# A change to a kernel

A Trainium2 kernel in raw Bass. Each change is traced through the code before it is run; then its result is given, and at the end why.

## The inputs

From the reference program:

~~~python
D_MODEL = 1024
BATCH = 1
SEQ = 256
DEPTH = 1
MOBA_HEADS = 8
MOBA_HEAD_DIM = 64
MOBA_BLOCK = 256
MOBA_TOPK = 3
MOBA_Q_CHUNK = 64
RG_WIDTH = D_MODEL
RG_BLOCKS = 16
RG_BLOCK_DIM = RG_WIDTH // RG_BLOCKS
RG_CONV = 4
RG_C = 8.0
RG_A_MIN = 0.9
RG_A_MAX = 0.999
DIFF_HEADS = 4
DIFF_HEAD_DIM = 64
DIFF_Q_BLOCK = 128
D_FF = 2816
FFN_CONV = 3
N_BRANCHES = 3
RMS_EPS = 1e-6
MOBA_WIDTH = MOBA_HEADS * MOBA_HEAD_DIM
DIFF_QK_WIDTH = DIFF_HEADS * 2 * DIFF_HEAD_DIM
DIFF_V_WIDTH = DIFF_HEADS * 2 * DIFF_HEAD_DIM
IN_WIDTHS = (MOBA_WIDTH, MOBA_WIDTH, MOBA_WIDTH, DIFF_QK_WIDTH, DIFF_QK_WIDTH, DIFF_V_WIDTH, RG_WIDTH, RG_WIDTH, N_BRANCHES * D_MODEL)
IN_COLS = sum(IN_WIDTHS)
_first_inputs = first_inputs
_narrow_inputs = first_inputs
DEPTH_2 = 2
POOL_WINDOWS = (2, 4, 8, 16)
N_POOL_GROUPS = 4
POOL_GROUP_DIM = D_MODEL // 16
POOL_WIDTH = N_POOL_GROUPS * POOL_GROUP_DIM
HEAD_DIM = 64
N_Q_HEADS = D_MODEL // 128
N_KV_HEADS = 2
GROUP = N_Q_HEADS // N_KV_HEADS
def setup_inputs(seed=0):
    out = dict(first_inputs(seed))
    for name, value in second_inputs(seed + 1).items():
        if name != "x":
            out[name + "_2"] = value
    return out
def setup_inputs(seed=0):
    import zlib
    import numpy as np
    out = dict(_drawn_inputs(seed))
    spreads = {}
    factors = {'pool_scale_2': 3.643, 'attn_sinks_2': 8.0}
    for name, (base, spread) in spreads.items():
        noise = np.random.default_rng([zlib.crc32(name.encode()), seed]).standard_normal(out[name].shape)
        drawn = base * np.exp(spread * noise) if base else spread * noise
        out[name] = jnp.asarray(drawn.astype(out[name].dtype))
    for name, factor in factors.items():
        out[name] = (out[name] * factor).astype(out[name].dtype)
    return out
~~~

## The kernel

This version passes the check below. Parts that the changes do not touch are left out, as marked.

~~~python
import math
from contextlib import ExitStack
import numpy as np
import concourse.bass as bass
from concourse import mybir
P = 128
S = 256
DM = 1024
KT = DM // P
HD = 64
FF = 2816
FT = FF // P
UPT = 2 * FT
NQT = S // P
LAYERS2 = 2
MOBA_H, DIFF_H = 8, 4
ALPHA = (2 * LAYERS2) ** 0.25
# ... lines 18 to 20 left out
RING = 3
WIN1, MERGE1 = 64, 16
WIN2, MERGE2 = 38, 8
DOWN_PARTS = (8, 7, 7)
DOWN = KT * len(DOWN_PARTS)
def unit_table():
# ... lines 27 to 37 left out
    phase("up1", "w_up1", UPT, (8,))
    phase("down1", "w_down1", KT, DOWN_PARTS)
    for l in range(LAYERS2):
        phase(f"win2{l}", f"w_win2{l}", WIN2, (8,))
        phase(f"merge2{l}", f"w_merge2{l}", KT, (8,))
        phase(f"wout2{l}", f"w_out2{l}", KT, (8,))
        phase(f"up2{l}", f"w_up2{l}", UPT, (8,))
        phase(f"down2{l}", f"w_down2{l}", KT, DOWN_PARTS)
    return units, start
UNITS, START = unit_table()
FFNS = ("1", "20", "21")
COLS = {}
def _columns():
    at = 0
    for name, n in [("norm_mix_g", KT), ("b_gate", 3 * KT), ("rg_conv", 5 * KT), ("rg_b_a", KT), ("rg_b_x", KT),
                    ("rg_lambda", KT), ("subln_g", 1), ("norm_ffn_g", KT), ("ffn_1", 4 * UPT), ("final_g", KT)]:
        COLS[name] = at
        at += n
    for l in range(LAYERS2):
        for name, n in [("pool_scale", 2), ("conv", 6), ("ln1_g", KT), ("ln1_b", KT), ("ffn_2", 3 * UPT),
# ... lines 58 to 63 left out
CONST = {"ident": 0, "swap": P, "alibi": 2 * P, "slide": 5 * P, "count": 8 * P, "freq": 8 * P + 2 * S}
NCONST = CONST["freq"] + 1
def constants():
# ... lines 67 to 74 left out
    for g, w in enumerate((2, 4, 8, 16)):
        col = CONST["count"] + (g // 2) * S
# ... lines 77 to 86 left out
def schedule():
# ... lines 88 to 90 left out
    b = START["win1"]
# ... lines 92 to 116 left out
    for l in range(LAYERS2):
        b = START[f"win2{l}"]
# ... lines 119 to 131 left out
    b = START["win1"]
    for i, name in enumerate(("prepare_scalars", "prepare_turns", "prepare_angles", "prepare_sines", "prepare_series",
# ... lines 134 to 140 left out
def build(nc, args, out):
# ... lines 142 to 144 left out
    with ctx:
# ... lines 146 to 149 left out
        raw = sb("raw", [P, RING, 8 * P])
        whi = sb("whi", [P, RING, 8 * P], r32)
        wlo = sb("wlo", [P, RING, 8 * P], r32)
        sb("line_x", [P, 112])
        xhi = sb("xhi", [P, KT, S], r32)
        xlo = sb("xlo", [P, KT, S], r32)
# ... lines 156 to 159 left out
        poolw = sb("poolw", [P, 2 * LAYERS2, P])
        const = sb("const", [P, NCONST])
        ones = sb("ones", [P, P])
# ... lines 163 to 171 left out
        acc = sb("acc", [P, 2, S])
# ... lines 173 to 181 left out
        dev = sb("dev", [P, KT, S])
# ... lines 183 to 205 left out
        bank = [ctx.enter_context(nc.psum_tensor(f"bank{i}", [P, 512], f32)) for i in range(8)]
        unit_bank = bank[0:3]
        ps_score, ps_turn, ps_out, ps_stat, ps_misc = bank[3:8]
        square_sums, dev_sums, shift_sum = ps_misc[:, 0:2], ps_score[:, 0:2], ps_stat[:, 0:S]
        spread_inverse, spread_mean = ps_out[:, 0:S], ps_turn[:, 0:S]
# ... lines 211 to 213 left out
        arrived = [sem(f"arrived{i}") for i in range(RING)]
        split_hi, split_lo = sem("split_hi"), sem("split_lo")
        unit_done = sem("unit_done")
        ones_set = sem("ones_set")
# ... lines 218 to 223 left out
        squared, dve_squared, summed, rooted, inverted, spread = (
            sem(n) for n in ("squared", "dve_squared", "summed", "rooted", "inverted", "spread"))
        normed_dve, normed_act, x_hi, x_lo, x_lo_pool = (sem(n) for n in ("normed_dve", "normed_act", "x_hi", "x_lo", "x_lo_pool"))
        res_new = sem("res_new")
        shift_ready, centred, dev_squared, scaled = (sem(n) for n in ("shift_ready", "centred", "dev_squared", "scaled"))
        added_q, added_d = sem("added_q"), sem("added_d")
# ... lines 230 to 245 left out
        def wait(eng, s, base, it=0, per=0):
            if isinstance(it, int):
# ... lines 248 to 251 left out
        def repeat(eng, name, count, per, body, peel_first=False):
            rounds = count // per
            lo, hi = (1 if peel_first else 0), rounds - 1
            n0 = START[name]
# ... lines 256 to 261 left out
            for i in range(hi * per, count):
# ... lines 263 to 281 left out
        def tile(ten, t, it=0, per=0):
            return ten[:, t:t + 1, :] if isinstance(it, int) else ten[:, bass.ds(it * per + t, 1), :]
        def tap(cols, width, k, i, it):
            a = COLS[cols] + width * i + k
            return vec[:, a:a + 1] if isinstance(it, int) else vec[:, bass.ds(it * (6 * width) + a, 1)]
# ... lines 287 to 293 left out
        FREE, RESULT, counts = [], {}, {}
        def results(name, n, s):
            RESULT.setdefault(name, len(FREE))
            for _ in range(n):
                counts[s.name] = counts.get(s.name, 0) + 1
                FREE.append((s, counts[s.name]))
# ... lines 300 to 304 left out
        results("up1", UPT, conv_done)
        results("down1", KT, res_new)
        for l in range(LAYERS2):
            results(f"win2{l}", WIN2, copied)
            results(f"merge2{l}", MERGE2, branch_read)
            results(f"wout2{l}", KT, res_new)
            results(f"up2{l}", UPT, conv_done)
            results(f"down2{l}", KT, res_new)
        def bank_of(r):
            return unit_bank[r % 3]
        def down_bank(name, t):
            return unit_bank[(RESULT[name] + t % 2) % 3]
        def copies_before(l):
            return 7 * KT + WIN2 * l
        BRANCH_BASE = {0: 0, KT: MERGE1, 2 * KT: MERGE1 + MERGE2}
        def branch_bank(r, which, t):
            return unit_bank[r % 3][:, which * S:(which + 1) * S] if which < 2 else (ps_stat, ps_misc)[t % 2][:, S:2 * S]
        def branch_part(base, t, branch):
            if branch == 0:
                return merged_tile(base, t)
            return tmp[:, 2 * (t % 2) + branch - 1, :]
        def merged_tile(base, t):
            return u1[:, XR + t, :] if base == 0 else u2[:, 42 + t % 2, :]
        def gate_tile(l, branch, t):
            return u1[:, GATE1 + branch * KT + t, :] if l is None else u2[:, GATE2 + branch * KT + t, :]
        NORMS = ("mix", "ffn", "final", "ln10", "ln20", "ln11", "ln21")
# ... lines 331 to 337 stand in the diff
        DVE_MOVES = 3
        NORMED, LOW, tally = {}, {}, {}
        def tell(s):
            tally[s.name] = tally.get(s.name, 0) + 1
            return s, tally[s.name]
        def dve_affine(which, t):
            return which not in LNI or (t in (2, 5) if which == NORMS[-1] else t % 2 == 1)
        for n in NORMS:
            for t in range(KT):
                NORMED[n, t] = tell(normed_dve if dve_affine(n, t) else normed_act)
                LOW[n, t] = tell(x_lo_pool if t in POOL_LOW else x_lo)
        def square_place(t, it):
            return as_tile(tmp[:, t % (4 if isinstance(it, int) else 2), :])
        @block.sync
        def _(sp):
# ... lines 353 to 356 left out
            def load(n, it=0, per=0):
                array, t, first, blocks = UNITS[n]
                wait(sp, split_lo, n - RING + 1, it, per)
                tiles = per // len(DOWN_PARTS) if array.startswith("w_down") else per
                src = args[array][t:t + 1] if isinstance(it, int) else args[array][bass.ds(it * tiles + t, 1)]
                sp.dma_start(raw[:, n % RING, 0:blocks * P], src[:, :, first * P:(first + blocks) * P].rearrange(
                    "o p n -> (o p) n")).then_inc(arrived[n % RING], 16)
            def loads(name, count, per):
                repeat(sp, name, count, per, lambda n, i, it: load(n, it, per))
            for n in range(RING):
# ... lines 367 to 371 left out
            for n in range(RING, WIN1 + MERGE1):
                load(n)
            loads("wout1", KT, 3)
            loads("up1", UPT, 6)
            loads("down1", DOWN, 6)
            for l in range(LAYERS2):
                for n in range(START[f"win2{l}"], START[f"merge2{l}"]):
# ... lines 379 to 381 left out
                loads(f"up2{l}", UPT, 6)
                loads(f"down2{l}", DOWN, 6)
# ... lines 384 to 388 left out
        def _(pool):
            count = [0]
            def link(ins):
                count[0] += 1
                ins.then_inc(pool_chain, 1)
                pool.wait_ge(pool_chain, count[0])
            pool.memset(ones[:], 1.0).then_inc(ones_set, 1)
            def step_scores(j):
                slope = head(j)[5]
                if slope is None:
# ... lines 399 to 403 left out
            def step_pool_sums(l):
# ... lines 405 to 412 left out
                for g, (src, t) in enumerate(((pads[0:64, 1, 0, 16:16 + S], 0), (pads[64:128, 2, 0, 16:16 + S], 0),
                                              (pads[0:64, 3, 1, 16:16 + S], 1), (s16, 1))):
                    lo = 64 * (g % 2)
                    rc = const[lo:lo + 64, CONST["count"] + t * S:CONST["count"] + (t + 1) * S]
                    dst = u2[lo:lo + 64, 39 + t, :]
                    link(pool.tensor_tensor(dst, src, rc, ALU.mult))
# ... lines 419 to 436 left out
            def ffn(f, name):
# ... lines 438 to 441 left out
                def body(n, i, it):
# ... lines 443 to 449 left out
                    if t or not isinstance(it, int):
                        low(t - 1, it)
                repeat(pool, name, UPT, 6, body, peel_first=True)
# ... lines 453 to 462 left out
                        else:
                            link(ins)
            def add_tile(t, sums, one, other, done, base):
                if t == 1:
                    pool.tensor_tensor(acc[:, sums, :], other, one, ALU.add).then_inc(done, 1)
                elif t > 1:
                    pool.wait_ge(done, base + t - 1)
                    pool.tensor_tensor(acc[:, sums, :], acc[:, sums, :], one, ALU.add).then_inc(done, 1)
            def low_parts(which, src):
                for t in POOL_LOW:
                    pool.wait_ge(*NORMED[which, t])
                    pool.wait_ge(x_hi, XHI[which] + t + 1)
# ... lines 475 to 484 stand in the diff
                for t in range(KT - 1):
                    pool.wait_ge(centred, KT * i + t + 1)
                    add_tile(t, 1, dev[:, t, :], dev[:, 0, :], added_d, (KT - 2) * i)
                    pool.wait_ge(dev_squared, KT * i + t + 1)
                    ring = 2 if which[:3] == "ln2" and t < 4 else 4
                    add_tile(t, 0, tmp[:, t % ring, :], tmp[:, 0, :], added_q, ACCQ[which])
                pool.wait_ge(mean_copied, i + 1)
                for t in range(DVE_MOVES, KT):
# ... lines 493 to 499 stand in the diff
            merge(0, 2)
            add_squares("ffn")
            low_parts("ffn", dev)
            ffn(0, "up1")
            add_squares("final")
            low_parts("final", x)
            for l in range(LAYERS2):
                for n in range(START[f"win2{l}"], START[f"merge2{l}"]):
                    steps(n)
                merge(KT * (1 + l), 1)
                layer_norm(f"ln1{l}")
                low_parts(f"ln1{l}", x)
                ffn(1 + l, f"up2{l}")
                layer_norm(f"ln2{l}")
                if l < LAYERS2 - 1:
                    low_parts(f"ln2{l}", x)
        @block.scalar
        def _(act):
            def hi_part(n, it=0, per=0):
                if n >= len(UNITS):
                    return
                blocks = UNITS[n][3]
                wait(act, arrived[n % RING], 16 * (n // RING + 1), it, 16 * per // RING)
                wait(act, unit_done, n - RING + 1, it, per)
                act.activation(whi[:, n % RING, 0:blocks * P], raw[:, n % RING, 0:blocks * P], ACT.Copy).then_inc(split_hi, 1)
            def norm_root(which, eps):
# ... lines 526 to 528 left out
                else:
                    act.wait_ge(summed, SUM[which])
                    src, scale = square_sums, 1.0 / DM
# ... lines 532 to 542 left out
            def norm_affine(which, last):
                g, b = which[:3] + "_g" + which[3], which[:3] + "_b" + which[3]
                for t in range(KT):
                    if dve_affine(which, t):
                        if not last:
                            act.wait_ge(*NORMED[which, t])
                            act.activation(xhi[:, t, :], x[:, t, :], ACT.Copy).then_inc(x_hi, 1)
                        continue
                    act.wait_ge(scaled, KT * LNI[which] + t + 1)
                    if not last:
                        act.activation(xhi[:, t, :], dev[:, t, :], ACT.Identity, scale=col(g, t), bias=col(b, t)).then_inc(x_hi, 1)
                    act.activation(x[:, t, :], dev[:, t, :], ACT.Identity, scale=col(g, t), bias=col(b, t)).then_inc(normed_act, 1)
            def norm_hi(which, src):
                for t in range(KT):
                    act.wait_ge(*NORMED[which, t])
                    act.activation(xhi[:, t, :], src[:, t, :], ACT.Copy).then_inc(x_hi, 1)
            act.wait_ge(prep, 1)
            load_sqrt()
            for t in range(0, KT, 2):
                act.wait_ge(load_x[t // 2], 16)
                act.activation(dev[:, t, :], x[:, t, :], ACT.Square).then_inc(squared, 1)
            norm_root("mix", RMS_EPS)
            hi_part(0)
            norm_hi("mix", dev)
            hi_part(1)
            hi_part(2)
# ... lines 569 to 583 left out
            def step_scores(j):
                act.wait_ge(logits, j + 1)
                s = j % 4
                for q, (a, b) in enumerate(((0, P), (P, 3 * P))):
# ... lines 588 to 656 left out
            def steps(n, last):
# ... lines 658 to 661 left out
                if n < last:
                    hi_part(n + 3)
# ... lines 664 to 666 left out
            for n in range(WIN1):
                act.wait_ge(unit_done, n + 1)
                ps = bank_of(n)[:, 0:S]
# ... lines 670 to 679 left out
            def merge(first, per_tile, base):
                for t in range(KT + 1):
                    if t < KT:
                        for u in range(per_tile):
                            hi_part(first + per_tile * t + u + 2)
# ... lines 685 to 688 left out
                    act.activation(xhi[:, t, :], merged_tile(base, t), ACT.Copy, scale=0.5).then_inc(m_hi, 1)
            merge(START["merge1"], 2, 0)
            def square(which, t, it=0):
                if which not in LNI:
                    wait(act, res_new, RES[which] + t + 1, it, 2)
                    act.activation(tile(dev, t, it, 2), tile(x, t, it, 2), ACT.Square).then_inc(squared, 1)
                    return
                wait(act, centred, KT * LNI[which] + t + 1, it, 2)
                if not isinstance(it, int):
                    wait(act, added_q, ACCQ[which] + t - 1, it, 2)
                elif t >= 4:
                    act.wait_ge(added_q, ACCQ[which] + t - 2)
                act.activation(square_place(t, it), tile(dev, t, it, 2), ACT.Square).then_inc(dev_squared, 1)
            def wout(first, which):
                for t in range(KT):
                    hi_part(first + t + 2)
                    if t == 0:
                        load_sqrt()
                    if which in LNI:
                        due = [] if t < 3 else [0, 1] if t == 3 else [t - 2] if t < KT - 1 else [KT - 3, KT - 2]
                    else:
                        due = [t - 1] if t else []
                    for u in due:
                        square(which, u)
# ... lines 713 to 719 stand in the diff
                repeat(act, name, DOWN, 6, body, peel_first=True)
                square(which, KT - 2)
                square(which, KT - 1)
            def ffn(f, name, cols, silu):
                def high(t, it=0):
# ... lines 725 to 731 stand in the diff
                    ps, dst = bank_of(RESULT[name] + i)[:, 0:S], (ugate, uval)[i % 2][:, r, :]
                    if silu:
                        act.activation(dst, ps, ACT.Copy, scale=tap(cols, 3, 2, i, it)).then_inc(conv_start, 1)
                    else:
                        act.activation(dst, ps, ACT.Identity, scale=tap(cols, 4, 2, i, it), bias=tap(cols, 4, 3, i, it)) \
                            .then_inc(conv_start, 1)
                    if i % 2:
                        wait(act, conv_done, KT + 2 * p + 1, it, 6)
                        act.activation(ugate[:, r, :], ugate[:, r, :], ACT.Silu if silu else ACT.Gelu_apprx_tanh).then_inc(gelued, 1)
# ... lines 741 to 757 stand in the diff
                    ps = bank_of(RESULT[f"win2{l}"] + i)[:, 0:S]
                    if i < 14:
                        if i in (6, 7):
                            dst = pads[:, 0, i - 6, 16:16 + S]
                        else:
                            dst = u2[:, i, :]
                        act.activation(dst, ps, ACT.Copy).then_inc(copied, 1)
                    else:
                        act.activation(u2[:, i, :], ps, ACT.Tanh, scale=0.5).then_inc(copied, 1)
                    steps(n, first + WIN2 - 1)
# ... lines 768 to 777 stand in the diff
            def product_of(ps, slot, block, hi, lo, first, last):
                w = slice(block * P, (block + 1) * P)
                pe.matmul(ps, whi[:, slot, w], hi, start=first, stop=False)
                pe.matmul(ps, whi[:, slot, w], lo, start=False, stop=False)
                return pe.matmul(ps, wlo[:, slot, w], hi, start=False, stop=last)
            def begin(n, result, it=0, per=0, rper=0, banks=3):
                wait(pe, split_lo, n + 1, it, per)
                if result is not None and result >= banks:
# ... lines 786 to 791 stand in the diff
                    if ready is not None:
                        pe.wait_ge(*ready[k])
                    mm = product_of(ps, n % RING, k, xhi[:, k, :], xlo[:, k, :], k == 0, k == KT - 1)
                mm.then_inc(unit_done, 1)
            def lows(which):
                return [LOW[which, t] for t in range(KT)]
            def token_sums(dst, sources):
                for h in range(2):
                    for i, (src, ready, count) in enumerate(sources):
                        if h == 0:
                            pe.wait_ge(ready, count)
                        mm = pe.matmul(dst[:, h:h + 1], src[:, h * P:(h + 1) * P], ones[:, 0:1], start=(i == 0),
                                       stop=(i == len(sources) - 1))
                return mm
# ... lines 806 to 829 stand in the diff
                wait(pe, misc_read, u)
                for t in range(4):
                    mm = pe.transpose(ps_misc[:, t * P:(t + 1) * P], u1[:, (VA, VC)[which] + t, half * P:(half + 1) * P], ident)
                mm.then_inc(misc_done, 1)
            def step_turn_v2(l):
                u = MISC[("turn_v2", l)]
                pe.wait_ge(copied, copies_before(l) + 2)
                wait(pe, misc_read, u)
                for half in range(NQT):
                    mm = pe.transpose(ps_misc[:, half * P:(half + 1) * P], u2[:, V2, half * P:(half + 1) * P], ident)
                mm.then_inc(misc_done, 1)
            def step_rope(l, i):
# ... lines 842 to 846 left out
            def step_scores(j):
# ... lines 848 to 855 left out
                pe.matmul(ps_score[:, P:3 * P], u[qp:qp + HD, q, P:2 * P], u[kp:kp + HD, k, :], start=True, stop=True,
                          skip_group_check=True).then_inc(scored, 1)
            def step_weights(w):
# ... lines 859 to 861 left out
                for i in range(3):
                    mm = pe.transpose(ps_turn[:, i * P:(i + 1) * P], prob[:, s, i * P:(i + 1) * P], ident)
                mm.then_inc(turned, 1)
# ... lines 865 to 880 left out
            def step_diff_stats():
# ... lines 882 to 885 left out
                for h in range(DIFF_H):
                    ps = (ps_misc, ps_out)[h // 2][:, (h % 2) * S:(h % 2) * S + S]
                    mm = pe.matmul(ps, ones[:], u1[:, KC + h, :], start=True, stop=True, skip_group_check=True)
                    if h == 1:
                        mm.then_inc(misc_done, 1)
                mm.then_inc(diff_sum, 1)
            def step_rg_gates(t):
# ... lines 893 to 897 left out
                for g in range(2):
                    mm = pe.matmul(ps_misc[:, g * S:(g + 1) * S], rgw[:, g * KT + t, :], u1[:, XR + t, :], start=True, stop=True,
                                   skip_group_check=True)
                mm.then_inc(misc_done, 1)
            def step_pool_mix(l):
# ... lines 903 to 905 left out
                for t in range(2):
                    mm = pe.matmul(ps_misc[:, t * S:(t + 1) * S], poolw[:, 2 * l + t, :], u2[:, 39 + t, :], start=True, stop=True,
                                   skip_group_check=True)
                mm.then_inc(misc_done, 1)
# ... lines 910 to 916 left out
            def merge(first, result, units, ready):
                n, r = first, result
                for t in range(KT):
                    for parts in units:
                        begin(n, r, banks=5 - len(units[0]))
                        if t == 0:
                            for s, v in ready:
                                pe.wait_ge(s, v)
                        b = 0
                        for which, (y, blocks) in enumerate(parts):
                            ps = branch_bank(r, which, t)
                            for k in range(blocks):
                                mm = product_of(ps, n % RING, b, yhi[:, y + k, :], ylo[:, y + k, :], k == 0, k == blocks - 1)
                                b += 1
                        mm.then_inc(unit_done, 1)
                        n, r = n + 1, r + 1
            def wout(name, base, which):
                for t in range(KT):
                    r = RESULT[name] + t
                    plain(START[name] + t, r, bank_of(r)[:, 0:S], ready=[(m_lo, base + k + 1) for k in range(KT)] if t == 0 else None)
                    if t == 1 and which in LNI:
                        layer_norm_shift(which)
# ... lines 939 to 945 stand in the diff
                    t, part = i // len(DOWN_PARTS), i % len(DOWN_PARTS)
                    begin(n, RESULT[name] + t if part == 0 else None, it, 6, 2, banks=2)
                    k0 = sum(DOWN_PARTS[:part])
                    if t == 0 and isinstance(it, int):
                        pe.wait_ge(f_lo, FT * f + k0 + DOWN_PARTS[part])
                    for k in range(DOWN_PARTS[part]):
                        mm = product_of(down_bank(name, t)[:, 0:S], n % RING, k, fhi[:, k0 + k, :], flo[:, k0 + k, :],
                                        k0 + k == 0, k0 + k == FT - 1)
                    mm.then_inc(unit_done, 1)
                    if which in LNI and i == len(DOWN_PARTS) and isinstance(it, int) and it == 0:
# ... lines 956 to 962 stand in the diff
                    pe.wait_ge(load_const, 16)
                steps(n)
            merge(START["merge1"], RESULT["merge1"], [[(0, 4), (12, 4)], [(4, 8)]],
                  [(out_read, DIFF_H + MOBA_H // 2), (diff_lo, DIFF_H), (rg_lo, KT)])
            wout("wout1", 0, "ffn")
            rms("ffn")
            up("up1", "ffn")
            down("down1", 0, "final")
# ... lines 971 to 979 stand in the diff
                wout(f"wout2{l}", KT * (1 + l), f"ln1{l}")
                layer_norm(f"ln1{l}")
                up(f"up2{l}", f"ln1{l}")
                down(f"down2{l}", 1 + l, f"ln2{l}")
                layer_norm(f"ln2{l}")
        @block.vector
        def _(dve):
            count = [0]
            def link(ins):
                count[0] += 1
                ins.then_inc(dve_chain, 1)
                dve.wait_ge(dve_chain, count[0])
            def lo_part(n, it=0, per=0):
                if n >= len(UNITS):
                    return
                w = slice(0, UNITS[n][3] * P)
                wait(dve, split_hi, n + 1, it, per)
                dve.tensor_tensor(wlo[:, n % RING, w], raw[:, n % RING, w], whi[:, n % RING, w].bitcast(f32), ALU.subtract) \
                    .then_inc(split_lo, 1)
            def low(dst, src, hi, done):
                dve.tensor_tensor(dst, src, hi.bitcast(f32), ALU.subtract).then_inc(done, 1)
            def on_diagonal(i, c, done):
# ... lines 1002 to 1011 stand in the diff
                        dve.tensor_tensor(dev[:, t, :], dev[:, t, :], mean_rows, ALU.add).then_inc(recentred_dve, 1)
                dve.wait_ge(spread, SUM[which])
            def low_part(which, t, src):
                if t in POOL_LOW:
                    return
# ... lines 1017 to 1024 stand in the diff
                            .then_inc(normed_dve, 1)
                    if s >= 2:
                        low_part(which, s - 2, dst)
            def deviation(which, t, it=0):
                wait(dve, shift_ready, LNI[which] + 1)
                wait(dve, res_new, RES[which] + t + 1, it, 2)
                dve.scalar_tensor_tensor(tile(dev, t, it, 2), as_tile(shift_sum), -1.0 / P, tile(x, t, it, 2), ALU.mult, ALU.add) \
                    .then_inc(centred, 1)
            def layer_norm(which, last):
                i = LNI[which]
                dve.wait_ge(dev_summed, i + 1)
                link(dve.tensor_scalar(statistic(NMEAN), dev_sums, -1.0 / DM, None, ALU.mult))
                on_diagonal(0, NMEAN, mean_ready)
                dve.tensor_tensor(statistic(MEAN2), statistic(NMEAN), statistic(NMEAN), ALU.mult).then_inc(mean_squared, 1)
                dve.wait_ge(mean_squared, i + 1)
                dve.wait_ge(summed, SUM[which])
                dve.scalar_tensor_tensor(statistic(VAR), square_sums, 1.0 / DM, statistic(MEAN2), ALU.mult, ALU.subtract).then_inc(var_ready, 1)
                invert(which)
                g, b = which[:3] + "_g" + which[3], which[:3] + "_b" + which[3]
                for s in range(KT + 3):
                    if s < KT:
                        if s < DVE_MOVES:
                            dve.wait_ge(recentred_dve, DVE_MOVES * i + s + 1)
                        else:
                            dve.wait_ge(recentred, (KT - DVE_MOVES) * i + s - DVE_MOVES + 1)
                        dve.tensor_tensor(dev[:, s, :], dev[:, s, :], spread_inverse, ALU.mult).then_inc(scaled, 1)
                    if 1 <= s <= KT and dve_affine(which, s - 1):
                        t = s - 1
                        dve.wait_ge(scaled, KT * i + t + 1)
                        dve.tensor_scalar(x[:, t, :], dev[:, t, :], col(g, t), col(b, t), ALU.mult, ALU.add).then_inc(normed_dve, 1)
                    if s >= 3 and not last:
                        low_part(which, s - 3, x)
            dve.memset(small[:, 92:93], RMS_EPS)
            dve.memset(small[:, 93:94], LN_EPS).then_inc(prep, 1)
            for t in range(1, KT, 2):
                dve.wait_ge(load_x[t // 2], 16)
# ... lines 1061 to 1068 stand in the diff
            def step_prepare_scalars():
                for at, name, n in ((HBA, "rg_b_a", KT), (HBX, "rg_b_x", KT), (HBG, "b_gate", 3 * KT)):
                    dve.tensor_scalar(small[:, at:at + n], col(name, 0, n), 0.5, None, ALU.mult)
                dve.tensor_scalar(small[:, G08:G08 + 1], col("subln_g"), 1.0 - LAM_INIT, None, ALU.mult)
                for i in range(2):
                    link(dve.tensor_tensor_reduce(out=lamdot[:], in0=col(f"lq{i + 1}", 0, HD), in1=col(f"lk{i + 1}", 0, HD), scale=1.0,
                                                  scalar=0.0, op0=ALU.mult, op1=ALU.add, accum_out=small[:, LAMS + i:LAMS + i + 1]))
                link(dve.tensor_scalar(neg, col("rg_lambda", 0, KT), -1.0, None, ALU.mult))
                dve.tensor_tensor(small[:, SP2:SP2 + KT], neg, col("rg_lambda", 0, KT), ALU.max).then_inc(prep, 1)
            def step_prepare_turns():
                dve.wait_ge(load_pos, 16)
                dve.wait_ge(load_const, 16)
# ... lines 1081 to 1116 left out
            def step_scores(j):
# ... lines 1118 to 1120 left out
                if slope is not None:
# ... lines 1122 to 1128 left out
                for q, (a, b) in enumerate(((0, P), (P, 3 * P))):
# ... lines 1130 to 1132 left out
                if slope is not None:
# ... lines 1134 to 1219 left out
            def steps(n, last):
# ... lines 1221 to 1223 left out
                if n < last:
                    lo_part(n + 3)
# ... lines 1226 to 1228 left out
            def merge(l, first, result, units, base):
                def split(t):
                    dve.wait_ge(m_hi, base + t + 1)
                    dve.scalar_tensor_tensor(xlo[:, t, :], merged_tile(base, t), 0.5, xhi[:, t, :].bitcast(f32), ALU.mult,
                                             ALU.subtract).then_inc(m_lo, 1)
                n, r = first, result
                for t in range(KT):
                    for unit, branches in enumerate(units):
                        lo_part(n + 2)
                        dve.wait_ge(unit_done, n + 1)
# ... lines 1239 to 1241 left out
                        for which, branch in enumerate(branches):
# ... lines 1243 to 1249 left out
            def residual(name, t, n, alpha, bank, it=0, per=0, tiles=0):
                wait(dve, unit_done, n + 1, it, per)
                dve.scalar_tensor_tensor(tile(x, t, it, tiles), tile(x, t, it, tiles), alpha, as_tile(bank[:, 0:S]), ALU.mult, ALU.add) \
                    .then_inc(res_new, 1)
            def wout(name, which, alpha):
                for t in range(KT):
                    lo_part(START[name] + t + 2)
# ... lines 1257 to 1259 left out
                    residual(name, t, START[name] + t, alpha, bank_of(RESULT[name] + t))
                if which in LNI:
                    deviation(which, KT - 1)
            def up(f, name, cols, width):
                def body(n, i, it):
                    lo_part(n + 2, it, 6)
                    q = KT + UPT * f + i
                    dst = (ugate, uval)[i % 2][:, (i // 2) % 3, :]
                    ps = bank_of(RESULT[name] + i)
                    wait(dve, conv_start, q + 1, it, 6)
                    dve.scalar_tensor_tensor(dst[:, 1:], ps[:, 0:S - 1], tap(cols, width, 1, i, it), dst[:, 1:], ALU.mult, ALU.add) \
                        .then_inc(tap1, 1)
                    wait(dve, tap1, q - KT + 1, it, 6)
                    dve.scalar_tensor_tensor(dst[:, 2:], ps[:, 0:S - 2], tap(cols, width, 0, i, it), dst[:, 2:], ALU.mult, ALU.add) \
                        .then_inc(conv_done, 1)
                repeat(dve, name, UPT, 6, body, peel_first=True)
            def down(name, which, alpha):
                def body(n, i, it):
                    lo_part(n + 2, it, 6)
                    t = i // 3
                    if which in LNI and i % 3 == 0 and not (isinstance(it, int) and t < 2):
# ... lines 1281 to 1288 left out
            for n in range(WIN1):
                if 24 <= n < 32:
                    t = n - 24
                    ps, xr = bank_of(n), u1[:, XR + t, :]
# ... lines 1293 to 1299 left out
            merge(None, START["merge1"], RESULT["merge1"], [(0, 2), (1,)], 0)
            wout("wout1", "ffn", 1.0)
            rms("ffn", "norm_ffn_g", dev)
            up(0, "up1", "ffn_1", 4)
            down("down1", "final", 1.0)
            rms("final", "final_g", x)
            for l in range(LAYERS2):
                lo_part(START[f"win2{l}"] + 2)
                for n in range(START[f"win2{l}"], START[f"merge2{l}"]):
                    steps(n, START[f"merge2{l}"] - 1)
                merge(l, START[f"merge2{l}"], RESULT[f"merge2{l}"], [(0, 1, 2)], KT * (1 + l))
                wout(f"wout2{l}", f"ln1{l}", ALPHA)
                layer_norm(f"ln1{l}", False)
                up(1 + l, f"up2{l}", f"ffn_2{l}", 3)
                down(f"down2{l}", f"ln2{l}", ALPHA)
                layer_norm(f"ln2{l}", l == LAYERS2 - 1)
ROUND = 1.5 * 2.0 ** 23
def _two_pi_parts():
    parts, rest = [], 2 * math.pi
    for _ in range(4):
# ... lines 1320 to 1344 left out
def layout(g):
# ... lines 1346 to 1357 left out
    put("norm_mix_g", _cols(g["norm_mix_g"][0]))
# ... lines 1359 to 1370 left out
    for l in range(LAYERS2):
# ... lines 1372 to 1399 left out
~~~

## The check

Each version is built for the chip and then run in the instruction-level simulator with its race detector on. The run must end, and the outputs must be finite and agree with the reference within bounds. A version can fail by a data race, a semaphore race, a deadlock, NaN or inf, wrong values, a read of memory that it has not written, or a refusal by the build. The simulator fills memory that was never written with NaN and refuses most reads of bytes that still belong to an earlier tile.

## Change 1, to the kernel above

~~~diff
--- before.py
+++ after.py
@@ -331,7 +331,7 @@
         XHI = {n: KT * i for i, n in enumerate(NORMS)}
         SUM = {n: i + 1 for i, n in enumerate(NORMS)}
         SQ = {"mix": 0, "ffn": KT // 2, "final": KT // 2 + KT}
-        ACCQ = {n: (KT - 2) * i for i, n in enumerate(NORMS)}
+        ACCQ = {n: (KT - 2) * i for i, n in enumerate(NORMS[1:])}
         LNI = {"ln10": 0, "ln20": 1, "ln11": 2, "ln21": 3}
         RES = {"ffn": 0, "final": KT, "ln10": 2 * KT, "ln20": 3 * KT, "ln11": 4 * KT, "ln21": 5 * KT}
         POOL_LOW = (4, 6)
@@ -475,10 +475,7 @@
                     pool.tensor_tensor(xlo[:, t, :], src[:, t, :], xhi[:, t, :].bitcast(f32), ALU.subtract).then_inc(x_lo_pool, 1)
             def add_squares(which):
                 for t in range(KT - 1):
-                    if which == "mix":
-                        pool.wait_ge((squared, dve_squared)[t % 2], t // 2 + 1)
-                    else:
-                        pool.wait_ge(squared, SQ[which] + t + 1)
+                    pool.wait_ge(squared, SQ[which] + t + 1)
                     add_tile(t, 0, dev[:, t, :], dev[:, 0, :], added_q, ACCQ[which])
             def layer_norm(which):
                 i = LNI[which]
@@ -493,7 +490,6 @@
                     if t == KT - 1:
                         pool.wait_ge(dev_squared, KT * (i + 1))
                     pool.tensor_tensor(dev[:, t, :], dev[:, t, :], mean_rows, ALU.add).then_inc(recentred, 1)
-            add_squares("mix")
             low_parts("mix", dev)
             for n in range(WIN1):
                 steps(n)
@@ -713,7 +709,8 @@
                 square(which, KT - 1)
             def down(name, which):
                 def body(n, i, it):
-                    hi_part(n + 2, it, 6)
+                    if i or not isinstance(it, int):
+                        hi_part(n + 2, it, 6)
                     if i % 3 == 1 and not (isinstance(it, int) and i < 6):
                         square(which, i // 3 - 2, it)
                 load_sqrt()
@@ -725,7 +722,8 @@
                     wait(act, product, FT * f + t + 1, it, 3)
                     act.activation(tile(fhi, t, it, 3), tile(fprod, t % 3), ACT.Copy).then_inc(f_hi, 1)
                 def body(n, i, it):
-                    hi_part(n + 2, it, 6)
+                    if i or not isinstance(it, int):
+                        hi_part(n + 2, it, 6)
                     p, r = FT * f + i // 2, (i // 2) % 3
                     wait(act, unit_done, n + 1, it, 6)
                     wait(act, product, p - 2, it, 3)
@@ -741,17 +739,19 @@
                     elif i or not isinstance(it, int):
                         high(i // 2 - 1, it)
                 repeat(act, name, UPT, 6, body, peel_first=True)
+                hi_part(START[name] + UPT + 2)
                 high(FT - 1)
             wout(START["wout1"], "ffn")
             norm_root("ffn", RMS_EPS)
+            hi_part(START["up1"] + 2)
             norm_hi("ffn", dev)
             ffn(0, "up1", "ffn_1", False)
             down("down1", "final")
             norm_root("final", RMS_EPS)
+            hi_part(START["win20"] + 2)
             norm_hi("final", x)
             for l in range(LAYERS2):
                 first = START[f"win2{l}"]
-                hi_part(first + 2)
                 for i in range(WIN2):
                     n = first + i
                     act.wait_ge(unit_done, n + 1)
@@ -768,10 +768,13 @@
                 merge(START[f"merge2{l}"], 1, KT * (1 + l))
                 wout(START[f"wout2{l}"], f"ln1{l}")
                 norm_root(f"ln1{l}", LN_EPS)
+                hi_part(START[f"up2{l}"] + 2)
                 norm_affine(f"ln1{l}", False)
                 ffn(1 + l, f"up2{l}", f"ffn_2{l}", True)
                 down(f"down2{l}", f"ln2{l}")
                 norm_root(f"ln2{l}", LN_EPS)
+                if l < LAYERS2 - 1:
+                    hi_part(START[f"win2{l + 1}"] + 2)
                 norm_affine(f"ln2{l}", l == LAYERS2 - 1)
         @block.tensor
         def _(pe):
@@ -786,6 +789,19 @@
                     ahead = 0 if isinstance(it, int) else rper
                     done, count = FREE[result - banks + ahead]
                     wait(pe, done, count - ahead, it, rper)
+            def warm(count):
+                for _ in range(count):
+                    pe.matmul(ps_stat[:, S:S + P], ones[:], ones[:], start=True, stop=True)
+            def ramp(n, result, ready):
+                for k in range(KT):
+                    for u in range(2):
+                        if k == 0:
+                            begin(n + u, result + u)
+                        if u == 0:
+                            pe.wait_ge(*ready[k])
+                        mm = product_of(bank_of(result + u)[:, 0:S], (n + u) % RING, k, xhi[:, k, :], xlo[:, k, :], k == 0, k == KT - 1)
+                        if k == KT - 1:
+                            mm.then_inc(unit_done, 1)
             def plain(n, result, ps, it=0, per=0, rper=0, ready=None):
                 begin(n, result, it, per, rper)
                 for k in range(KT):
@@ -806,24 +822,44 @@
             def spread_out(dst, i):
                 return pe.matmul(dst, ones[:], diag[:, i, :], start=True, stop=True)
             def rms(which):
-                last = (dve_squared, KT // 2) if which == "mix" else (squared, SQ[which] + KT)
-                sources = [(acc[:, 0, :], added_q, ACCQ[which] + KT - 2), (dev[:, KT - 1, :], *last)]
+                warm(2)
+                sources = [(acc[:, 0, :], added_q, ACCQ[which] + KT - 2), (dev[:, KT - 1, :], squared, SQ[which] + KT)]
                 token_sums(square_sums, sources).then_inc(summed, 1)
+                warm(4)
                 pe.wait_ge(inverted, SUM[which])
                 spread_out(spread_inverse, 1).then_inc(spread, 1)
+                warm(8)
+            def first_rms(which):
+                warm(10)
+                for t in range(KT):
+                    pe.wait_ge((squared, dve_squared)[t % 2], t // 2 + 1)
+                    for h in range(2):
+                        mm = pe.matmul(square_sums[:, h:h + 1], dev[:, t, h * P:(h + 1) * P], ones[:, 0:1], start=(t == 0 and h == 0),
+                                       stop=(t == KT - 1), skip_group_check=True)
+                    if t in (3, 5):
+                        warm(3 if t == 3 else 8)
+                mm.then_inc(summed, 1)
+                warm(4)
+                pe.wait_ge(inverted, SUM[which])
+                spread_out(spread_inverse, 1).then_inc(spread, 1)
+                warm(7)
             def layer_norm_shift(which):
                 pe.wait_ge(res_new, RES[which] + 1)
                 pe.matmul(shift_sum, ones[:], x[:, 0, :], start=True, stop=True).then_inc(shift_ready, 1)
             def layer_norm(which):
                 i = LNI[which]
+                warm(4)
                 token_sums(dev_sums, [(acc[:, 1, :], added_d, (KT - 2) * (i + 1)), (dev[:, KT - 1, :], centred, KT * (i + 1))]) \
                     .then_inc(dev_summed, 1)
                 token_sums(square_sums, [(acc[:, 0, :], added_q, ACCQ[which] + KT - 2), (tmp[:, 3, :], dev_squared, KT * (i + 1))]) \
                     .then_inc(summed, 1)
                 pe.wait_ge(mean_ready, i + 1)
                 spread_out(spread_mean, 0).then_inc(mean_spread, 1)
+                warm(3)
                 pe.wait_ge(inverted, SUM[which])
                 spread_out(spread_inverse, 1).then_inc(spread, 1)
+                if which != NORMS[-1]:
+                    warm(17)
             def step_turn_v(which, half):
                 u = MISC[("turn_v", which, half)]
                 pe.wait_ge(copied, 12 * (which + 1))
@@ -939,7 +975,11 @@
             def up(name, which):
                 def body(n, i, it):
                     r = RESULT[name] + i
-                    plain(n, r, bank_of(r)[:, 0:S], it, 6, 6, ready=lows(which) if i == 0 and isinstance(it, int) else None)
+                    if i < 2 and isinstance(it, int):
+                        if i == 0:
+                            ramp(n, r, lows(which))
+                        return
+                    plain(n, r, bank_of(r)[:, 0:S], it, 6, 6)
                 repeat(pe, name, UPT, 6, body, peel_first=True)
             def down(name, f, which):
                 def body(n, i, it):
@@ -956,7 +996,7 @@
                         layer_norm_shift(which)
                 repeat(pe, name, DOWN, 6, body, peel_first=True)
             pe.wait_ge(ones_set, 1)
-            rms("mix")
+            first_rms("mix")
             for n in range(WIN1):
                 plain(n, n, bank_of(n)[:, 0:S], ready=lows("mix") if n == 0 else None)
                 if n == 12:
@@ -971,9 +1011,10 @@
             rms("final")
             for l in range(LAYERS2):
                 name = f"win2{l}"
-                for i in range(WIN2):
+                ramp(START[name], RESULT[name], lows("ln20" if l else "final"))
+                for i in range(2, WIN2):
                     r = RESULT[name] + i
-                    plain(START[name] + i, r, bank_of(r)[:, 0:S], ready=lows("ln20" if l else "final") if i == 0 else None)
+                    plain(START[name] + i, r, bank_of(r)[:, 0:S])
                     steps(START[name] + i)
                 merge(START[f"merge2{l}"], RESULT[f"merge2{l}"], [[(0, 2), (2, 4), (6, 2)]],
                       [(out_read, 8 + 4 * (l + 1)), (pool_lo, l + 1), (gconv_lo, 2 * l + 2)])
@@ -1002,10 +1043,12 @@
                 for h in range(2):
                     ins = dve.tensor_scalar(diag[:, i, h * P:(h + 1) * P], ident, statistic(c + h, 1), None, ALU.mult)
                 ins.then_inc(done, 1)
-            def invert(which):
+            def invert(which, after=None):
                 dve.wait_ge(rooted, SUM[which])
                 link(dve.reciprocal(statistic(INVERSE), statistic(DEVIATION)))
                 on_diagonal(1, INVERSE, inverted)
+                if after is not None:
+                    lo_part(after)
                 if which in LNI:
                     dve.wait_ge(mean_copied, LNI[which] + 1)
                     for t in range(DVE_MOVES):
@@ -1017,8 +1060,8 @@
                 dve.wait_ge(x_hi, XHI[which] + t + 1)
                 dve.wait_ge(*NORMED[which, t])
                 low(xlo[:, t, :], src[:, t, :], xhi[:, t, :], x_lo)
-            def rms(which, gain, dst):
-                invert(which)
+            def rms(which, gain, dst, after=None):
+                invert(which, after)
                 for s in range(KT + 2):
                     if s < KT:
                         dve.scalar_tensor_tensor(dst[:, s, :], x[:, s, :], col(gain, s), spread_inverse, ALU.mult, ALU.mult) \
@@ -1061,8 +1104,7 @@
                 dve.tensor_tensor(dev[:, t, :], x[:, t, :], x[:, t, :], ALU.mult).then_inc(dve_squared, 1)
             dve.wait_ge(load_vec, 16)
             dve.wait_ge(load_ident, 16)
-            lo_part(0)
-            rms("mix", "norm_mix_g", dev)
+            rms("mix", "norm_mix_g", dev, after=0)
             lo_part(1)
             lo_part(2)
             neg, z, z2, poly = (soft[:, i, :] for i in range(4))
~~~

### Trace

1. The hunks in order.
   - `ACCQ` is enumerated over `NORMS[1:]`.
   - The Pool `add_squares("mix")` and its `squared`/`dve_squared` branch go.
   - ACT `down` and `up` skip `hi_part` at peeled i=0. Explicit `hi_part` calls for START+2 appear after `up` and after each `norm_root`.
   - PE gains `warm` (writes `ps_stat[:, S:S+P]`), `ramp` (two units interleaved over k, in two unit banks) and `first_rms` (accumulates into `square_sums` in `ps_misc`). Warms enter `rms` and `layer_norm`.
   - PE `up` and `win2` use `ramp`, and the `win2` loop starts at 2.
   - DVE `lo_part(0)` moves into `invert`.

2. `ACCQ`. The new bases are ffn 0, final 6, ln10 12, ln20 18, ln11 24, ln21 30. Pool now increments `added_q` first for ffn: t=1 gives 1, and t=6 gives 6. PE waits `ACCQ["ffn"] + KT - 2` = 6, and the next norm starts at 6. ACT's `square` takes its counts from the same dictionary. `ACCQ["mix"]` no longer exists, and its only user, `rms("mix")` on PE, is replaced. The counts agree.

3. Removed Pool block. Does anything still need `acc` from mix? `first_rms` reads `dev[:, t]` directly, after `(squared, dve_squared)[t % 2], t // 2 + 1`. t=0 waits for squared 1, t=3 for dve_squared 2, and t=7 for dve_squared 4. ACT writes the even tiles and DVE the odd ones, so each read is covered. DVE overwrites `dev` only after `spread` reaches 1, which PE issues behind those reads. Closed.

4. `first_rms` accumulation. Only t=0,h=0 has start. That start clears the bits of the `ps_misc` bank. The h=1 matmul at t=0 then finds column 1 clear and overwrites, and t=1..7 add to both columns. This is the first idiom of the Trainium skill's PSUM page: one `first_mm`, with the groups in disjoint columns. Warms at t=3 and t=5 start groups in `ps_stat`, a different bank, so no bits of `ps_misc` are lost. The values hold.

5. Moved ACT splits around `up`. `wout` calls `hi_part(first+t+2)`; at t=7 this is up+1. The new call makes up+2, and peeled i=0, which also meant up+2, is skipped; i=1 makes up+3. The last `up` trip, i=43, makes START[up]+45 = down+1. The call after the repeat makes START+46 = down+2, and peeled i=0 of `down` is skipped. Each unit is split once, in order.

6. Moved splits around `win2`. `down` at i=23 makes next+1. `hi_part(win20+2)` follows `norm_root("final")`, and win21+2 follows that of ln20. The old `hi_part(first+2)` is removed. Symbolic loop trips still call `hi_part`, because `it` is not an int there.

7. Can an early split deadlock? For up+2 ACT waits `unit_done` at START[up], meaning all of `wout` is done. The load of up+2 waits `split_lo` at START[up], which DVE reaches in its `wout` at t=5. For down+2 the waits are `unit_done` and `split_lo` at START[down]. Neither needs `high(FT - 1)`. Closed. For DVE `lo_part(0)`, `on_diagonal(1, INVERSE, inverted)` is issued first. ACT reaches `hi_part(0)` after its root, independently of DVE's later work, so no cycle appears.

8. `ramp`. At k=0 it runs `begin(n)`, three matmuls, then `begin(n+1)`. The second needs `split_lo` at n+2; DVE's preceding `wout` or `down` made units up to START+1. Free banks: after `down`, with base R, the results use banks R and R+1 mod 3. `win2` result R+8 goes to bank (R+2)%3, and R+9 to R%3, which waits for down tile 6. For k=1..7 the two groups stay in different banks. `unit_done` increments in order at k=7. The `lows` waits cover both units, since u=1 uses the same k. Closed.

9. `up` body: peeled i=0 ramps both units and i=1 returns; the tail i values exceed 1. In `win2`, PE `steps` is no longer called for START and START+1. The schedule lines are left out, so whether PE had a step there cannot be read.

10. `warm` operands: `ones` is [128,128] on both sides, and the output columns are 256..383. The initial `wait_ge(ones_set, 1)` precedes the first warm. `merge` reads `ps_stat[:, S:2*S]` through `branch_bank` at even t, but `wout` waits for all `m_lo` counts before any later warm. Those columns have no live data.

11. Who else touches that bank? `shift_sum = ps_stat[:, 0:S]` is columns 0..255 of the same 2 KiB bank. DVE reads it in `deviation`: `scalar_tensor_tensor(tile(dev...), as_tile(shift_sum), ...)`. Are those reads finished when PE reaches `warm(4)` in `layer_norm`?

12. Run the end of `wout20`, t=7. PE issues `plain` for the eighth unit, whose last matmul increments `unit_done`. It then enters `layer_norm("ln10")` and issues `warm(4)` with no wait before it. DVE waits for that same `unit_done`, runs `residual` to bring `res_new` to RES+8, then runs `deviation(which, KT - 1)` on `shift_sum`. PE's first wait that implies DVE's progress is in `token_sums`: `added_d` and `centred` at KT*(i+1). It stands after the four warms.

13. Could an earlier edge cover the pair? `begin` for t=7 waits only for the result three before it, and `shift_ready` runs from PE to DVE, not back. So the warm writes of bytes 1024..1535 are unordered against DVE's read of bytes 0..1023 of the bank. The same partitions are used, so all four quadrants coincide. The PSUM page of the Trainium skill says that a TensorE write and a VectorE read of one bank and quadrant at once collide even at disjoint columns, with wrong reads. Previously the first PE instruction there was the waited `token_sums`, into `ps_score`.

14. Other warms. In `rms` no `shift_sum` read is open. In `layer_norm`, `warm(3)` and `warm(17)` come after the `centred` wait, and DVE's later PSUM operands are in `ps_out`, `ps_score` and `ps_misc`. Only the leading `warm(4)` is exposed, once per layer norm, four times in all.

15. Weighing. Counts, splits, ramp and accumulation close. The open fault is the bank conflict in step 13; the bytes are disjoint, so the arithmetic stays right unless the collision itself is checked. The omitted PE steps are a lesser, unseen risk. The forecast is a reported conflict on the `ps_stat` bank at the first layer norm, with real doubt over whether disjoint columns are flagged.

Verdict before the run: it fails with a data race (chance of passing: 42 in 100).

### Result

The version failed with a data race.

~~~text
PsumBankConflict: PSUM bank conflict (core 0): PE WRITE(bank6) and the earlier DVE READ(bank6) both use PSUM bank 6, partitions 0-31, and nothing orders them: the earlier instruction is DVE instruction #807 and engine PE is only synchronized with DVE instructions through #803.
Prior Instruction I-14994 : DVE TensorScalarPtr wait:S[res_new]>=22 out=[dt.float32@dev_set+1280:[[2048, 128], [1, 256]]] in=[dt.float32@bank6_set:[[512, 128], [1, 256]], -0.0078125, dt.float32@x_set+1280:[[2048, 128], [1, 256]]] op0=AluOpType.mult reverse0=False op1=AluOpType.add reverse1=False apply_transpose=False is_tensor_scalar_addr=False is_scalar_tensor_tensor=True is_tensor_tensor_scan=False negate_second_output=False  update:S[centred]++1
Current Instruction I-9751 :  PE Matmult out=[dt.float32@bank6_set+256:[[512, 128], [1, 128]]] in=[dt.float32@ones_set:[[128, 128], [1, 128]], dt.float32@ones_set:[[128, 128], [1, 128]]] start_tensor_calc=True stop_tensor_calc=True tile_size=(128, 128) tile_position=(0, 0) 
~~~

## Trying a fix

Steps 11 to 13 found it: bank6 is `ps_stat`, PE's write at +256 is the leading `warm(4)`, and DVE #807 is `deviation` of tile 5, waiting `res_new` 22, beyond PE's #803. A repair must put all `centred` increments before `warm(4)`; one place serves every layer norm.

~~~diff
--- before.py
+++ after.py
@@ -849,4 +849,5 @@
             def layer_norm(which):
                 i = LNI[which]
+                pe.wait_ge(centred, KT * (i + 1))
                 warm(4)
                 token_sums(dev_sums, [(acc[:, 1, :], added_d, (KT - 2) * (i + 1)), (dev[:, KT - 1, :], centred, KT * (i + 1))]) \
~~~

`deviation` is the only printed reader of `shift_sum`, and each call increments `centred`, so the count `KT * (i + 1)` orders all eight reads before the warms. The same count is waited on by `token_sums` already, so no new cycle arises, and the warms stay ahead of the `added_d` wait. The remaining risk is a later fault hidden by this stop, such as the two PE `steps` calls skipped in `win2` or left-out users of `ps_stat`; that risk looks moderate to small. Chance of passing: 85 in 100.

The patched version passed the check.

The run confirms that PE's wait for `centred` ahead of `warm(4)` orders the warms behind DVE's reads; the patched version was not run on a chip. It cures the fault and adds no count that `token_sums` did not already wait for. The leading warms can no longer run beside the `deviation` reads that are still open. The wait is not the only possible repair, as the "must" of the try has it: warms into a bank that no other engine is using at that time would not need it. The feared second fault from the skipped PE `steps` or left-out `ps_stat` users did not show.

## Why change 1 failed

The rule goes by bank and quadrant, not by bytes: a TensorE write must be ordered, before or after, against another engine's access to the same bank and quadrant, as the PSUM page has it. Before the change the `centred` wait, placed for `dev`, also protected `shift_sum`, because no PE write of `ps_stat` stood between `wout` or `down` and that wait. A chip is exposed whenever the two accesses overlap; that overlap is not run.

The trace in hindsight. The forecast was right, and steps 11 to 13 decided it. Step 13 is false in one detail: `begin` for t=7 does not wait only for the result three before it, since it also waits for `split_lo` n + 1, a DVE increment. DVE makes that increment in `lo_part` at t=5, before the `residual` of tile 5, so the read stays open. Step 12 followed the tile 7 read; the message names tile 5, open for the same reason. False: step 15, "the arithmetic stays right unless the collision itself is checked"; colliding reads mostly return wrong data on trn2, as step 13 itself says. Step 1 is false where it puts a START+2 `hi_part` call after each `norm_root`: the change adds none after that of `"mix"` or of `"ln21"`. Step 2 is false where it calls PE's `rms("mix")` the only user of `ACCQ["mix"]`: Pool's `add_squares("mix")` used it too, and the change removes that call as well. The result settles that disjoint columns are flagged. Step 9 rested on left-out schedule lines; the patched version also starts the `win2` loop at 2, and it passes.

To carry over. When filler matmuls are added on PE, list every tensor sharing the target's PSUM bank and quadrants, and check that every read or write of them by another engine is ordered, before or after, against each filler; disjoint columns do not help.
